# A change to a kernel

A Trainium2 kernel in raw Bass. Each change is traced through the code before it is run; then its result is given, and at the end why.

## The inputs

From the reference program:

~~~python
D_MODEL = 1024
BATCH = 1
SEQ = 256
DEPTH = 1
GRID_W = 64
CTX_LEN = 256
HEAD_DIM = 64
GLA_WIDTH = D_MODEL // 4
RWKV_WIDTH = D_MODEL // 4
SSD_WIDTH = D_MODEL - GLA_WIDTH - RWKV_WIDTH
GLA_HEADS = GLA_WIDTH // HEAD_DIM
GLA_DV = HEAD_DIM
GLA_DK = HEAD_DIM // 2
GLA_KEY_WIDTH = GLA_HEADS * GLA_DK
GLA_GATE_RANK = 16
GLA_GATE_TAU = 16.0
GLA_CHUNK = 16
RWKV_HEADS = RWKV_WIDTH // HEAD_DIM
RWKV_N = HEAD_DIM
RWKV_DECAY_RANK = 32
RWKV_A_RANK = 32
RWKV_GATE_RANK = 64
RWKV_DECAY_SCALE = 0.606531
RWKV_LN_EPS = 64e-5
SSD_HEADS = SSD_WIDTH // HEAD_DIM
SSD_P = HEAD_DIM
SSD_N = 128
SSD_GROUPS = 2
SSD_CONV = 4
SSD_CHUNK = 64
N_EXPERTS = 32
TOP_K = 4
D_FF = D_MODEL
SWIGLU_LIMIT = 7.0
SWIGLU_ALPHA = 1.702
NORM_EPS = 1e-6
GLA_COLS = 2 * GLA_KEY_WIDTH + 2 * GLA_WIDTH + 2 * GLA_GATE_RANK
RWKV_COLS = 3 * RWKV_WIDTH + 2 * RWKV_DECAY_RANK + RWKV_A_RANK + RWKV_GATE_RANK
SSD_XBC = SSD_WIDTH + 2 * SSD_GROUPS * SSD_N
IN_COLS = GLA_COLS + RWKV_COLS + SSD_COLS
~~~

The reference program's inputs, by name, type and shape:

~~~text
x: float32 [1, 256, 1024]
c: float32 [1, 1024]
ctx: float32 [1, 256, 1024]
c_ctx: float32 [1024]
w_ada: float32 [1, 1024, 6144]
b_ada: float32 [1, 6144]
norm1_g: float32 [1, 1024]
norm2_g: float32 [1, 1024]
w_in: float32 [1, 1024, 3280]
gla_gate_w: float32 [1, 2, 16, 128]
gla_gate_b: float32 [1, 2, 128]
gla_norm_g: float32 [1, 4, 64]
rw_mu: float32 [1, 2, 928]
rw_w0: float32 [1, 2, 256]
rw_w2: float32 [1, 2, 32, 256]
rw_a0: float32 [1, 256]
rw_a2: float32 [1, 32, 256]
rw_g2: float32 [1, 64, 256]
rw_kk: float32 [1, 256]
rw_ka: float32 [1, 256]
rw_rk: float32 [1, 4, 64]
rw_lnx_g: float32 [1, 4, 64]
rw_lnx_b: float32 [1, 4, 64]
ssd_conv_w: float32 [1, 4, 1024]
ssd_conv_b: float32 [1, 1024]
ssd_dt_bias: float32 [1, 2, 8]
ssd_a_log: float32 [1, 2, 8]
ssd_d: float32 [1, 8]
ssd_norm_g: float32 [1, 512]
w_out: float32 [1, 1024, 1024]
router_w: float32 [1, 1024, 32]
router_b: float32 [1, 32]
moe_w_gu: float32 [1, 32, 1024, 2048]
moe_b_gu: float32 [1, 32, 2048]
moe_w_down: float32 [1, 32, 1024, 1024]
moe_b_down: float32 [1, 32, 1024]
final_norm_g: float32 [1024]
~~~

## The kernel

This version passes the check below. Parts that the changes do not touch are left out, as marked.

~~~python
from contextlib import ExitStack
import concourse.bass as bass
import numpy as np
from concourse import mybir
from concourse.alu_op_type import AluOpType as ALU
F32 = mybir.dt.float32
I32 = mybir.dt.int32
ACT = mybir.ActivationFunctionType
P = 128
D, L, NT = 1024, 256, 512
KD = D // P
GRID_W = 64
# ... lines 13 to 15 left out
WORDS = 53152
# ... lines 17 to 22 left out
GLA0, RW0, SSD0, DT0 = 0, 800, 1728, 3264
(C_ID, C_TI, C_ONE, C_TIB, C_TX, C_TXB, C_BTI, C_BTX, C_BTIB, C_BTXB, C_HEAD) = range(11)
# ... lines 25 to 31 left out
def constants():
    u, t = np.arange(P)[:, None], np.arange(P)[None, :]
    same = u // 64 == t // 64
    blocks = [u == t, u <= t, u >= 0 * t, u >= t, u < t, u > t, (u <= t) & same, (u < t) & same,
              (u >= t) & same, (u > t) & same, same]
    for b in NC_LEVELS:
        blocks.append((u // (2 * b) == t // (2 * b)) & (u // b % 2 != t // b % 2))
    blocks.append(2.0 * (u == t))
    v = np.arange(2 * P)[None, :]
    wide = (u // 32 == v // 64)
    last = np.zeros((P, P))
    last[:, :64] = np.arange(64)
    last[:, 64] = np.arange(P) % E
    last[:, 65] = (np.arange(P) // E + 1) * SLOTS
    last[:, 66] = last[:, 65]
    last[:, 80:96] = u % 32 == np.arange(16)[None, :]
    last[:, 96:128] = u % 32 == np.arange(32)[None, :]
    small = np.zeros((P, 3 * P))
    r, q = u % 64, np.arange(64)[None, :]
    for i, m in enumerate((r < q, r > q, r <= q, r >= q, r == q)):
        small[:, 64 * i:64 * i + 64] = m
    return np.ascontiguousarray(np.concatenate([np.broadcast_to(b, (P, P)) for b in blocks] + [wide, last, small], 1),
                                dtype=np.float32)
class Rounds:
    def __init__(self, table, full, free):
        self.full, self.free, self.at = full, free, {}
# ... lines 58 to 65 left out
    def claim(self, pe, name):
        g, _, before, _ = self.at[name]
        if before > 0:
            pe.wait_ge(self.free[g], before)
    def filled(self, name, ins):
        ins.then_inc(self.full[self.at[name][0]], 1)
    def arrived(self, eng, name):
        g, value, _, _ = self.at[name]
        eng.wait_ge(self.full[g], value)
    def drained(self, name, ins):
        ins.then_inc(self.free[self.at[name][0]], 1)
    def partly(self, eng, name, parts):
        g, _, before, _ = self.at[name]
        eng.wait_ge(self.free[g], before + parts)
    def emptied(self, eng, name):
        g, _, _, after = self.at[name]
        eng.wait_ge(self.free[g], after)
# ... lines 83 to 98 left out
W_GROUPS = [(SSD0 + 1024, 512, ("B", "C")), (SSD0 + 512, 512, ("xs0", "xs1")), (SSD0, 512, ("z0", "z1")),
            (0, 512, ("gq", "gv")), (512, 288, ("og", "lg")), (RW0, 512, ("rr", "rk")), (RW0 + 512, 416, ("rv", "low"))]
ADA_AFTER = (1, 1, 1, 1, 2, 1, 1, 0, 2, 1, 2, 1, 1, 1)
RECIP_AT = 3
# ... lines 103 to 109 stand in the diff
        t += [("gz", 0, 1)] if n == "rk" else []
        t.append((n, (i + 1) % 3, 1))
    for i in (1, 2):
        t += [(f"ada{i}", 3, 1), (f"mt{i}", 3, 1)]
# ... lines 114 to 187 left out
def hybrid_block(nc, a):
    with ExitStack() as ctx:
        sem = lambda name: ctx.enter_context(nc.semaphore(name))
        arena = ctx.enter_context(nc.sbuf_tensor("arena", [P, WORDS], F32))
        ints = ctx.enter_context(nc.sbuf_tensor("ints", [P, 2 * EXTRA + 8], I32))
        PS = ctx.enter_context(nc.psum_tensor("PS", [P, 8, 512], F32))
        class Area:
            def __init__(self, start, end):
                self.at, self.end = start, end
            def take(self, *shape):
                n = int(np.prod(shape))
                ap = arena[:, self.at:self.at + n]
                self.at += n
                assert self.at <= self.end, (self.at, self.end, shape)
                if len(shape) == 2:
                    ap = ap.rearrange("p (a b) -> p a b", a=shape[0])
                if len(shape) == 3:
                    ap = ap.rearrange("p (a b c) -> p a b c", a=shape[0], b=shape[1])
                if len(shape) == 4:
                    ap = ap.rearrange("p (a b c d) -> p a b c d", a=shape[0], b=shape[1], c=shape[2])
# ... lines 208 to 226 stand in the diff
            slots[s] = keep.take(2048)
        big0 = keep.at - 4096
        u_area = Area(keep.at, WORDS)
# ... lines 230 to 235 left out
        xtok, hT = None, None
        tail = Area(WORDS - 8192, WORDS)
        xtok, hT = tail.take(4, D), tail.take(KD, NT)
# ... lines 239 to 245 stand in the diff
        dtk = sb_.take(4, 16)
        adt, wct, cumc = sb_.take(4, 16), sb_.take(2, 16), sb_.take(4, 16)
# ... lines 248 to 328 left out
        bdn = arena[:, glu_at:glu_at + D]
        ring_start = [slots[q] for q in (0, 6, 8, 10, 2, 4)] + [xT.rearrange("p k t -> p (k t)"), h2T.rearrange("p k t -> p (k t)")]
        ring = [arena[:, ap.offset:ap.offset + 4096] for ap in ring_start]
        full = [sem(f"pair_full{g}") for g in range(4)]
        free = [sem(f"pair_free{g}") for g in range(4)]
        R = Rounds(round_table(), full, free)
# ... lines 335 to 349 stand in the diff
        conv_init, conv_silu = named("conv_init conv_silu")
        dt_abs, dt_exp, dt_ready, ctx_w, xw_ready = named("dt_abs dt_exp dt_ready ctx_w xw_ready")
# ... lines 352 to 360 left out
        sel_ready, selw_ready, gathered, hg_ready, glu_ready, sig_ready, act_ready = named(
            "sel_ready selw_ready gathered hg_ready glu_ready sig_ready act_ready")
# ... lines 363 to 369 stand in the diff
        def o_of(h):
            return h % 2 * 2 + h // 2
# ... lines 372 to 376 left out
        def small_mask(i, *shape):
            m = C[:, C_SMALL:C_SMALL + 3, :].rearrange("p a b -> p (a b)")[:, 64 * i:64 * i + 64]
            for _ in shape:
                m = m.unsqueeze(1)
            return m.to_broadcast([P, *shape, 64])
# ... lines 382 to 388 left out
            return Nv[d][:, d, :, :] if i == 1 else Sh[d][:, i - 2, :, :]
        def chunk_of(i, d):
# ... lines 391 to 397 stand in the diff
        for i, (name, _) in enumerate(PROJ):
            used += [("in", g) for g, (_, _, names) in enumerate(W_GROUPS) if names[-1] == name]
            used += [("ada", n_ada + j) for j in range(ADA_AFTER[i])]
            n_ada += ADA_AFTER[i]
        loads += [streamed(kind, n) for kind, n in (("in", 0), ("in", 1), ("ada", 8), ("ada", 9))]
        loads += [streamed(kind, n + 2) for kind, n in used if n + 2 < (len(W_GROUPS) if kind == "in" else 24)]
        loads += [(2 + n, 1, "out", n) for n in range(4)]
        base = [0] * 14
        holder = [None] * 14
        place, before = {}, {}
        for s, width, kind, n in loads:
            before[kind, n] = sorted({h for h in holder[s:s + width] if h})
            base[s] += 1
# ... lines 411 to 424 stand in the diff
            q = PER * i + s
            return q % RING, m * 3 + q // RING
        def extra_at(j, s):
            return s, j + E * PER // RING
        block = ctx.enter_context(nc.Block())
        @block.sync
        def _(sp):
# ... lines 432 to 481 stand in the diff
            sp.dma_start(bdn[0:E, 0:D], a["moe_b_down"][0]).then_inc(late_in, 16)
            def load_slot(r, e, s):
                src = gu_k[bass.ds(e, 1), s, :, :] if s < 4 else dn_k[bass.ds(e, 1), s - 4, :, :]
                sp.dma_start(ring[r], src.rearrange("a p c -> p (a c)")).then_inc(ring_full[r], 16)
            for q in range(PER * GROUP):
                r, used = q % RING, q // RING
                if used:
                    sp.wait_ge(ring_free[r], used)
                elif r in (4, 5):
                    for x in range(2):
                        sp.wait_ge(slot_free[2 * r - 6 + x], base[2 * r - 6 + x])
                elif r == 6:
                    R.emptied(sp, "n2")
                    sp.wait_ge(h2_ready, 1)
                    R.emptied(sp, "xk0")
                    R.emptied(sp, "xk1")
                elif r == 7:
                    R.arrived(sp, "m5")
                    R.arrived(sp, "fg")
                    R.emptied(sp, "hk0")
                    R.emptied(sp, "hk1")
                load_slot(r, q // PER, q % PER)
            with sp.Fori(1, E // GROUP) as m:
                for i in range(GROUP):
                    for s in range(PER):
                        r, used = ring_at(m, i, s)
                        sp.wait_ge(ring_free[r], used)
                        load_slot(r, m * GROUP + i, s)
            R.emptied(sp, "lst")
            extra = sp.value_load(ints[0:1, 0:1], min_val=0, max_val=EXTRA)
            with sp.If(extra > 0):
                with sp.Fori(0, extra) as j:
                    e = sp.value_load(ints[0:1, bass.ds(j + 8, 1)], min_val=0, max_val=E - 1)
                    for s in range(PER):
                        r, used = extra_at(j, s)
                        sp.wait_ge(ring_free[r], used)
                        load_slot(r, e, s)
            for i in range(2):
                sp.wait_ge(out_ready, i + 1)
                sp.dma_start(a["out"][0, i * P:(i + 1) * P, :], xk[:, i, :]).then_inc(out_done, 16)
# ... lines 522 to 531 stand in the diff
                ins.then_inc(pool_step, 1)
                steps[0] += 1
# ... lines 534 to 536 left out
            for i, b in enumerate((P,) + NC_LEVELS):
# ... lines 538 to 600 left out
            pool.memset(ibase, 0.0).then_inc(zeroed, 1)
        @block.scalar
        def _(act):
            steps = [0]
            def step(ins):
                ins.then_inc(act_step, 1)
                steps[0] += 1
# ... lines 608 to 647 stand in the diff
            act.wait_ge(squares1, 4)
            for i in range(4):
# ... lines 650 to 657 left out
            R.drained("dtp", act.copy(dt_quarters, pair("dtp", 512)))
            conv = {"B": (BT, 4, NT), "C": (CT, 6, L), "xs0": (xsT[:, 0:2, :], 0, NT), "xs1": (xsT[:, 2:4, :], 2, NT)}
            def conv_start(name):
                dst, tile, n = conv[name]
                R.arrived(act, name)
                for j in range(2):
                    act.activation(dst[:, j, :], pair(name)[:, 512 * j:512 * j + n], ACT.Identity,
                                   bias=pc[:, 88 + 60 + tile + j:88 + 61 + tile + j],
                                   scale=pc[:, 88 + 28 + 16 + tile + j:88 + 29 + 16 + tile + j]).then_inc(conv_init, 1)
            def conv_end(name):
                dst, _, n = conv[name]
                R.emptied(act, name)
                act.activation(dst, dst, ACT.Silu).then_inc(conv_silu, 1)
# ... lines 671 to 675 left out
            conv_start("xs1")
            conv_end("xs0")
# ... lines 678 to 684 stand in the diff
            for q in range(2):
# ... lines 686 to 690 left out
            step(act.copy(KQ[:, 0, :], pair("gq")[:, 512 + L:1024]))
            R.drained("gq", act.copy(gkc, pair("gq")[:, 512:512 + L]))
            R.arrived(act, "gv")
            R.drained("gv", act.copy(gvT.rearrange("p a b -> p (a b)"), pair("gv")))
# ... lines 695 to 702 left out
            R.drained("xst0", act.copy(xtk[:, 0:2, :].rearrange("p a b -> p (a b)"), pair("xst0")))
            R.arrived(act, "xst1")
            R.drained("xst1", act.copy(xtk[:, 2:4, :].rearrange("p a b -> p (a b)"), pair("xst1")))
# ... lines 706 to 708 left out
            R.drained("gk", act.copy(gkt.rearrange("p a b -> p (a b)"), pair("gk", 256)))
            R.arrived(act, "gvt")
            R.drained("gvt", act.copy(gvk.rearrange("p a b -> p (a b)"), pair("gvt")))
            R.arrived(act, "gc")
            R.drained("gc", act.copy(gcum.rearrange("p a b -> p (a b)"), pair("gc", 512)))
# ... lines 714 to 716 left out
            R.drained("Bt", act.copy(Btok[:, :, :].rearrange("p a b -> p (a b)"), pair("Bt", 512)))
# ... lines 718 to 721 left out
            for h in range(8):
# ... lines 723 to 742 left out
                if h == 7:
                    R.arrived(act, "rg")
                    R.drained("rg", act.copy(rgt.rearrange("p a b -> p (a b)"), pair("rg", 512)))
# ... lines 746 to 755 left out
            R.drained("rvt", act.copy(Vt.rearrange("p a b -> p (a b)"), pair("rvt")))
# ... lines 757 to 768 left out
            def tokens_out(s):
                for d in range(2):
                    name = f"bk{s}{d}"
                    Q.arrived(act, name)
                    Q.drained(name, act.copy(bt[d][:, s % 2].rearrange("p x k -> p (x k)"), bank(name)))
                for d in range(2):
                    name = f"at{s}{d}"
                    Q.arrived(act, name)
                    Q.drained(name, act.copy(Z[d][:, s % 2, :, 1, :].rearrange("t (p c) k -> t c p k", p=2),
                                             bank(name, 256).rearrange("t (c p k) -> t c p k", c=2, p=2)))
            def values_out(s):
                for d in range(2):
                    name = f"bv{s}{d}"
                    Q.arrived(act, name)
                    Q.drained(name, act.copy(Z[d][:, s % 2, :, 0, :], bank(name, 256).rearrange("t (o v) -> t o v", o=4)))
            def solved_out(s):
                for d in range(2):
                    name = f"qg{s}{d}"
                    Q.arrived(act, name)
                    Q.drained(name, act.copy(QG[d].rearrange("t o x k -> t (o x k)"), bank(name)))
            def updates_out(s):
                for d in range(2):
# ... lines 791 to 794 left out
                    Q.drained(name, act.copy(Nv[d], banks(name, 128)))
# ... lines 796 to 826 left out
            R.drained("m5", act.copy(m5r, pair("m5")))
            R.arrived(act, "fg")
            R.drained("fg", act.copy(fgr, pair("fg")))
# ... lines 830 to 832 left out
            R.drained("xk0", act.copy(xk[:, 0, :], pair("xk0")))
            R.arrived(act, "xk1")
            R.drained("xk1", act.copy(xk[:, 1, :], pair("xk1")))
# ... lines 836 to 844 left out
            R.drained("hk0", act.copy(by_parity(h2k[:, 0, :]), in_pairs(pair("hk0"))))
            R.arrived(act, "hk1")
            R.drained("hk1", act.copy(by_parity(h2k[:, 1, :]), in_pairs(pair("hk1"))))
            act.wait_ge(rt_max, 1)
            act.activation(rt1, rt1, ACT.Exp).then_inc(rt_exp, 1)
            def copy_gathered(half, count, buffer, bank):
                act.wait_ge(gathered, count)
                act.copy(hg[:, buffer, 4 * half:4 * half + 4, :].rearrange("p k t -> p (k t)"), PS[:, bank, :]).then_inc(hg_ready, 1)
# ... lines 853 to 855 left out
            def copy_actT(n, half, src):
                act.wait_ge(actT_done, n * 2 + (half + 1))
                act.copy(actT[:, 2 * half:2 * half + 2].rearrange("p a b c -> p (a b c)"), src).then_inc(actT_ready, 1)
            def copy_selT(n, buffer):
                act.wait_ge(selT_done, n + 1)
                act.copy(SW[:, buffer, :], PS[:, 3, 0:L]).then_inc(sw_ready, 1)
            def expert(m, i, gathers):
# ... lines 863 to 872 left out
                act.copy(ye, PS[:, 3, :]).then_inc(ye_ready, 1)
            def extra_expert(j):
                n = j + E
                act.wait_ge(gathered, j + (E + 1))
                act.copy(hg[:, 0, 0:4, :].rearrange("p k t -> p (k t)"), PS[:, 2, :]).then_inc(hg_ready, 1)
# ... lines 878 to 884 left out
                act.copy(ye, PS[:, 3, :]).then_inc(ye_ready, 1)
# ... lines 886 to 904 left out
        def level_out(dve, i, step, settle):
            for part, h0 in (("a", 0), ("b", 2)):
# ... lines 907 to 910 left out
                src = level_blocks(i, part)
                if i == 1:
                    ins = dve.tensor_copy(blocks[:, :, 1:3, :], src)
                else:
                    mask = Cb(C_LEVEL + i - 2).bitcast(I32).unsqueeze(1).unsqueeze(1).to_broadcast([P, 2, 2, P])
                    ins = dve.copy_predicated(blocks[:, :, 0:4:3, :], mask, src)
                R.drained(f"l{i}{part}", ins)
        @block.vector
        def _(dve):
            steps = [0]
            def step(ins):
                ins.then_inc(vec_step, 1)
                steps[0] += 1
            def settle():
                dve.wait_ge(vec_step, steps[0])
# ... lines 926 to 936 stand in the diff
            dve.tensor_scalar(small[:, 4:8], small[:, 0:4], 1.0 / D, EPS, ALU.mult, ALU.add).then_inc(var1, 1)
            dve.wait_ge(root_ready, 1)
            run(dve.reciprocal(small[:, 12:16], small[:, 8:12]))
            dve.wait_ge(ident_in, 16)
            for i in range(4):
                dve.tensor_scalar(diagR[:, i, :], Cb(C_ID), small[:, 12 + i:13 + i], None, ALU.mult).then_inc(diag_ready, 1)
            def modulation(i):
                R.arrived(dve, f"ada{i}")
                if i:
                    R.arrived(dve, f"mt{i - 1}")
                R.drained(f"ada{i}", dve.tensor_copy(modrow, pair(f"ada{i}", 512)))
                R.arrived(dve, f"mt{i}")
                R.drained(f"mt{i}", dve.tensor_tensor(
                    mod[:, 16 * i:16 * i + 16, :].rearrange("p (j c) s -> p j c s", j=4),
                    pair(f"mt{i}", 512).rearrange("p (c j r) -> p j c r", c=4, j=4)[:, :, :, 0:2],
                    pc[:, 16 * i:16 * i + 16].rearrange("p (j c) -> p j c", j=4).unsqueeze(3).to_broadcast([P, 4, 4, 2]), ALU.add))
                R.emptied(dve, f"mt{i}")
            modulation(0)
            dve.scalar_tensor_tensor(out=A1, in0=mod[:, 8:16, :], scalar=1.0,
                                     in1=pc[:, 64:72].unsqueeze(2).to_broadcast([P, 8, 2]),
                                     op0=ALU.add, op1=ALU.mult).then_inc(mod_ready, 1)
            dve.wait_ge(mod_ready, 1)
            for i in range(4):
# ... lines 960 to 963 left out
                ins = dve.tensor_scalar(hT[:, k, L:NT], pair(f"h{i}")[:, 512 + L:1024], A1[:, k, 0:1], mod[:, k, 0:1],
# ... lines 965 to 971 stand in the diff
            for b in range(2):
                step(dve.tensor_copy(dcol[64 * b:64 * b + 64, :], dall[64 * b:64 * b + 64, b:8:2]))
# ... lines 974 to 976 left out
            def add_neighbours(dst, src, n, taps, name, last):
                work = []
                for off, wgt in taps:
                    for d_, s_ in zip(rows_of(dst, n), rows_of(src, n)):
                        w = d_.shape[2]
                        lo, hi = max(0, -off), w - max(0, off)
                        work.append((d_[:, :, lo:hi], s_[:, :, lo + off:hi + off], wgt))
                for i, (d_, s_, wgt) in enumerate(work):
# ... lines 985 to 990 left out
            for i, name in enumerate(("B", "C", "xs0", "xs1")):
                dst, tile, n = conv[name]
# ... lines 993 to 1021 left out
            for i, name in enumerate(("rr", "rk", "rv", "low")):
                R.arrived(dve, name)
                for j, (dst, m, n) in enumerate(shifted[name]):
                    c = 2 * i + j
                    src = pair(name)[0:m, 512 * j:512 * j + n]
# ... lines 1027 to 1092 left out
            def gather_heads(q):
                R.arrived(dve, f"yp{q}")
                R.drained(f"yp{q}", dve.scalar_tensor_tensor(out=cat[:, 4 + q, :], in0=xsT[:, q, L:NT], scalar=dcol[:, q:q + 1],
# ... lines 1096 to 1263 left out
            def outputs_out(s):
                for d in range(2):
# ... lines 1266 to 1271 left out
                    dst = oT[:, :, cols].rearrange("p c (q t) -> p q c t", q=2)
# ... lines 1273 to 1312 left out
            flat = lambda ap: ap.rearrange("p a b -> p (a b)")
            R.drained("rm", dve.scalar_tensor_tensor(out=flat(oT), in0=pair("rm", 512), scalar=-1.0 / 64, in1=flat(oT), op0=ALU.mult, op1=ALU.add))
            R.emptied(dve, "rm")
            dve.tensor_tensor(osq, flat(oT), flat(oT), ALU.mult).then_inc(squares_ready, 1)
# ... lines 1317 to 1320 left out
            run(dve.tensor_tensor(flat(oT), flat(oT), bon_tmp, ALU.mult))
# ... lines 1322 to 1328 left out
            for j in range(8):
                step(dve.tensor_scalar(dg[:, j, :], Cb(C_ID), mod[:, 40 + j, 0:1], None, ALU.mult))
                ins = dve.tensor_scalar(dg[:, 8 + j, :], Cb(C_ID), pc[:, 80 + j:81 + j], None, ALU.mult)
                if j < 7:
                    step(ins)
# ... lines 1334 to 1339 stand in the diff
                                                   in1=xT[:, k, :], op0=ALU.mult, op1=ALU.add)
                    if j < 3:
# ... lines 1342 to 1346 left out
            dve.tensor_tensor(sq2, flat(xT), flat(xT), ALU.mult).then_inc(squares_ready, 1)
            R.arrived(dve, "n2")
            R.drained("n2", dve.tensor_scalar(r2, pair("n2", L), 1.0 / D, EPS, ALU.mult, ALU.add))
            dve.wait_ge(root_ready, 3)
            run(dve.reciprocal(r2, r2))
            for k in range(KD):
                dve.scalar_tensor_tensor(out=h2T[:, k, :], in0=xT[:, k, :], scalar=A2[:, k:k + 1], in1=r2,
                                         op0=ALU.mult, op1=ALU.mult).then_inc(h2_scaled, 1)
            R.arrived(dve, "rt")
            R.drained("rt", dve.tensor_tensor(lgt, pair("rt", 64).rearrange("p (a b) -> p a b", a=2), rbb.unsqueeze(1).to_broadcast([P, 2, E]), ALU.add))
# ... lines 1357 to 1367 left out
            src, dst = rt4, spos
            for sh in (1, 2, 4, 8, 16):
                step(dve.tensor_tensor(dst[:, :, sh:E], src[:, :, sh:E], src[:, :, 0:E - sh], ALU.add))
                run(dve.tensor_copy(dst[:, :, 0:sh], src[:, :, 0:sh]))
                src, dst = dst, src
# ... lines 1373 to 1399 left out
            dve.wait_ge(zeroed, 2)
# ... lines 1401 to 1477 left out
            dve.tensor_scalar(small[:, 16:18], small[:, 16:18], 1.0 / D, EPS, ALU.mult, ALU.add).then_inc(f_var, 1)
# ... lines 1479 to 1483 left out
        def _(pe):
            owed = []
            def mm(out, lhsT, rhs, start=True, stop=True, skip=False):
                ins = pe.matmul(out, lhsT, rhs, start=start, stop=stop, skip_group_check=skip)
                return ins
            def pay(ins):
                if owed:
                    ins.then_inc(owed.pop(0), 1)
                return ins
            def stay_busy(name, n):
                for _ in range(n):
# ... lines 1495 to 1511 stand in the diff
                if n % 8 == 0:
                    R.claim(pe, f"ada{i}")
# ... lines 1514 to 1525 stand in the diff
            def modulation_columns(i):
                R.emptied(pe, f"ada{i}")
                R.claim(pe, f"mt{i}")
                for c in range(4):
                    ins = pe.transpose(pair(f"mt{i}")[:, c * P:c * P + P], modrow[:, c * P:c * P + P], ident)
# ... lines 1531 to 1536 left out
                if n >= 4:
                    stay_busy("h0", BUSY_ADA)
# ... lines 1539 to 1545 stand in the diff
                    k = 2 * i + j
                    for t in range(4):
                        ins = mm(pair(f"h{i}")[:, 512 * j + t * P:512 * j + t * P + P], xtok[:, t, k * P:k * P + P], diagR[:, t, :])
                        if not (j == 1 and t == 3):
                            pay(ins)
                R.filled(f"h{i}", ins)
# ... lines 1552 to 1558 stand in the diff
                ins = mm(pair("dtp")[32 * j:32 * j + 32, 0:512], w, hT[:, k, :], start=k < 4, stop=k >= 4, skip=True)
            R.filled("dtp", ins)
            pe.wait_ge(consts_in, 16)
# ... lines 1562 to 1566 left out
            tiles, n_ada, n_name = dict(PROJ), 8, 0
            for g, (c0, w, names) in enumerate(W_GROUPS):
                s, nth = place["in", g]
                wt = w_in_tile(g)
                pe.wait_ge(slot_full[s], 16 * nth)
                for name in names:
                    R.claim(pe, name)
                    work = tiles[name]
                    for j, (col, m, lat) in enumerate(work):
                        n = L if lat else NT
                        for k in range(KD):
                            ins = mm(pair(name)[0:m, 512 * j:512 * j + n], wt[:, k, col - c0:col - c0 + m], hT[:, k, NT - n:NT],
# ... lines 1579 to 1596 left out
            pe.wait_ge(consts_in, 16)
# ... lines 1598 to 1727 left out
            for i in range(9):
                if i:
                    pe.wait_ge(lk_ready, i)
                src = KQ if i == 0 else lk[:, (i - 1) % 2, :].rearrange("p (x t) -> p x t", x=2)
                for part, h0 in (("a", 0), ("b", 2)):
                    R.claim(pe, f"l{i}{part}")
                    for s in range(2):
                        t = 1 - s if i == 1 else s
                        for hh in range(2):
                            rows = slice(32 * (h0 + hh), 32 * (h0 + hh) + 32)
# ... lines 1738 to 1805 left out
            def tokens(s):
# ... lines 1807 to 1977 left out
            def project(i, tiles_k):
                for k in tiles_k:
                    s, nth = place["out", k // 2]
                    if i == 0 and k % 2 == 0:
                        pe.wait_ge(slot_full[s], 16 * nth)
# ... lines 1983 to 2064 left out
            def scatter(buffer, ts, last=False):
                for t in ts:
                    for half in range(2):
                        rows = slice(64 * half, 64 * half + 64)
# ... lines 2069 to 2169 left out
                    extra_expert(j)
            pe.wait_ge(ye_ready, extra + (E + 1))
# ... lines 2172 to 2188 stand in the diff
    aps["out"] = nc.dram_tensor("out_0", (1, L, D), F32, kind="ExternalOutput").ap()
    hybrid_block(nc, aps)
    return run_bass_kernel_spmd(nc, [arrays], core_ids=[0]).results[0]["out_0"]
~~~

## The check

Each version is built for the chip and then run in the instruction-level simulator with its race detector on. The run must end, and the outputs must be finite and agree with the reference within bounds. A version can fail by a data race, a semaphore race, a deadlock, NaN or inf, wrong values, a read of memory that it has not written, or a refusal by the build. The simulator fills memory that was never written with NaN and refuses most reads of bytes that still belong to an earlier tile.

## Change 1, to the kernel above

~~~diff
--- before.py
+++ after.py
@@ -103,7 +103,7 @@
 BUSY_ADA = 5
 TILE_ORDER = ((0, 1, 2, 3), (1, 0, 3, 2))
 def round_table():
-    t = [("x0", 0, 1), ("x1", 1, 1), ("prm", 2, 1), ("ada0", 3, 1), ("mt0", 0, 1)]
+    t = [("ada0", 3, 1), ("mt0", 0, 1)]
     t += [(f"h{i}", i % 2 + 2, 2) for i in range(4)]
     t += [("dtp", 0, 1), ("dt", 1, 1)]
     for i, (n, _) in enumerate(PROJ):
@@ -208,19 +208,22 @@
                 return ap
         keep = Area(0, WORDS)
         C = keep.take(C_N, P)
-        pc = keep.take(162)
+        prm = keep.take(170)
+        pc, dall = prm[:, 0:162], prm[:, 162:170]
+        mats_at = keep.at
         w0b, gbb = keep.take(512), keep.take(256)
         dtb, alog, rbb = keep.take(16), keep.take(16), keep.take(E)
         W2A, gwb, g2w = keep.take(512), keep.take(256), keep.take(256)
         dtw_at = keep.at
         dtw, rtw = keep.take(KD, 16), keep.take(KD, E)
+        mats = arena[:, mats_at:keep.at]
         dtw_and_next = arena[:, dtw_at:dtw_at + KD * 16 + 16]
         csil = keep.take(KD, 32)
         modrow = keep.take(512)
         mod = keep.take(48, 2)
         A1, A2 = keep.take(KD, 2), keep.take(KD)
         small = keep.take(64)
-        muc, dall, dcol = keep.take(8), keep.take(8), keep.take(4)
+        muc, dcol = keep.take(8), keep.take(4)
         xT, cat = keep.take(KD, L), keep.take(KD, L)
         slots = [None] * 14
         for s in (2, 3, 4, 5, 0, 1):
@@ -239,7 +242,6 @@
         for s in range(2):
             slots[12 + s] = hT.rearrange("p k t -> p (k t)")[:, 2048 * s:2048 * s + 2048]
         sa = Area(scratch0, WORDS - 8192)
-        prow = sa.take(2, P)
         diagR = sa.take(4, P)
         sb_ = Area(scratch0, WORDS - 8192 + 4096)
         xtk, Btok = sb_.take(4, 512), sb_.take(2, 256)
@@ -335,15 +337,15 @@
         bank_full = [sem(f"bank_full{g}") for g in range(8)]
         bank_free = [sem(f"bank_free{g}") for g in range(8)]
         Q = Rounds(rwkv_round_table(), bank_full, bank_free)
+        named = lambda names: [sem(n) for n in names.split()]
         ident_in = sem("ident_in")
-        consts_in, rows_in, x_in, mats_in = sem("consts_in"), sem("rows_in"), sem("x_in"), sem("mats_in")
+        consts_in, params_in, x_in, mats_in, xT_in = named("consts_in params_in x_in mats_in xT_in")
         late_in = sem("late_in")
         zeroed = sem("zeroed")
         slot_full = {s: sem(f"slot_full{s}") for s in (0, 1, 2, 3, 4, 5, 12, 13)}
         ring_full = [sem(f"ring_full{r}") for r in range(RING)]
         ring_free = [sem(f"ring_free{r}") for r in range(RING)]
         slot_free = {s: sem(f"slot_free{s}") for s in (0, 1, 2, 3, 4, 5, 12, 13)}
-        named = lambda names: [sem(n) for n in names.split()]
         vec_step, act_step, moe_vec = named("vec_step act_step moe_vec")
         pool_step, kk_norm = named("pool_step kk_norm")
         silu_c, squares1, var1, root_ready, diag_ready, mod_ready = named("silu_c squares1 var1 root_ready diag_ready mod_ready")
@@ -363,7 +365,6 @@
         ye_ready, selT_done, sw_ready, scattered, y_init = named("ye_ready selT_done sw_ready scattered y_init")
         actT_done, actT_ready, te_ready, extra_pos = named("actT_done actT_ready te_ready extra_pos")
         y_read, f_sq, f_var, out_ready, out_done = named("y_read f_sq f_var out_ready out_done")
-        N_ROWS, N_MATS = 22, 18
         def pair(name, n=1024):
             g = R.group(name)
             return PS[:, 2 * g:2 * g + 2, :].rearrange("p a b -> p (a b)")[:, 0:n]
@@ -391,7 +392,7 @@
             return i % 2 if d == 0 else 1 - i % 2
         def Cb(i, n=1):
             return C[:, i:i + n, :].rearrange("p a b -> p (a b)")
-        loads = [(n if n < 6 else n + 6, 1, "ada", n) for n in range(8)]
+        loads = [(s, 2, "ada", 2 * m) for m, s in enumerate((0, 2, 4, 12))]
         def streamed(kind, n):
             return (2 * ((n + 1) % 2), 2, "in", n) if kind == "in" else (4 + n % 2, 1, "ada", n)
         used, n_ada = [], 8
@@ -411,14 +412,14 @@
             place[kind, n] = (s, base[s])
             for q in range(s, s + width):
                 holder[q] = (s, base[s])
+        for n in range(0, 8, 2):
+            place["ada", n + 1] = place["ada", n]
         def w_in_tile(n):
             s = place["in", n][0]
             lo = {0: big0, 2: big0 - 8192}[s]
             w = W_GROUPS[n][1]
             return arena[:, lo:lo + KD * w].rearrange("p (k c) -> p k c", k=KD)
-        w_ada_k = a["w_ada"][0].rearrange("(k p) c -> k p c", p=P)
-        w_in_k = a["w_in"][0].rearrange("(k p) c -> p k c", p=P)
-        w_out_k = a["w_out"][0].rearrange("(k p) c -> p k c", p=P)
+        w_in_at = [sum(P * KD * w for _, w, _ in W_GROUPS[:g]) for g in range(len(W_GROUPS))]
         gu_k = a["moe_w_gu"][0].rearrange("e (j p i) c -> e j p (i c)", p=P, i=2)
         dn_k = a["moe_w_down"][0].rearrange("e (j p i) c -> e j p (i c)", p=P, i=4)
         def ring_at(m, i, s):
@@ -432,50 +433,38 @@
             def slot_wait(kind, n):
                 for s, count in before[kind, n]:
                     sp.wait_ge(slot_free[s], count)
-            sp.dma_start(Cb(C_ID), a["consts"][:, 0:P]).then_inc(ident_in, 16)
-            sp.dma_start(xtok[:, 0:2, :], a["ctx"][0].rearrange("(i p) d -> p i d", p=P)).then_inc(x_in, 16)
-            sp.dma_start(xtok[:, 2:4, :], a["x"][0].rearrange("(i p) d -> p i d", p=P)).then_inc(x_in, 16)
             def load_ada(n):
                 s = place["ada", n][0]
                 slot_wait("ada", n)
-                sp.dma_start(slots[s], w_ada_k[n % 8, :, n // 8 * 2048:n // 8 * 2048 + 2048]).then_inc(slot_full[s], 16)
+                if n < 8:
+                    first = arena[:, slots[s].offset:slots[s].offset + 4096]
+                    sp.dma_start(first, a["ada_first"][n // 2].rearrange("p k c -> p (k c)")).then_inc(slot_full[s], 16)
+                else:
+                    sp.dma_start(slots[s], a["ada_rest"][n - 8]).then_inc(slot_full[s], 16)
+            sp.dma_start(prm, a["params"]).then_inc(params_in, 16)
+            sp.dma_start(Cb(C_ID), a["consts"][:, 0:P]).then_inc(ident_in, 16)
+            for n in (0, 2, 4):
+                load_ada(n)
+            sp.dma_start(xtok, a["tokens"]).then_inc(x_in, 16)
+            load_ada(6)
+            sp.dma_start(mats, a["mats"]).then_inc(mats_in, 16)
             sp.dma_start(Cb(1, C_N - 1), a["consts"][:, P:]).then_inc(consts_in, 16)
-            sp.wait_ge(rows_in, 16 * N_ROWS)
-            for n in range(8):
-                load_ada(n)
-            sp.wait_ge(zeroed, 1)
-            def mats(dst, src):
-                sp.dma_start(dst, src).then_inc(mats_in, 16)
-            def spread(dst, src):
-                mats(dst, src.partition_broadcast(P))
-            for d in range(2):
-                spread(w0b[:, 256 * d:256 * d + 256], a["rw_w0"][0, d, :])
-                spread(gbb[:, P * d:P * d + P], a["gla_gate_b"][0, d, :])
-                spread(dtb[:, 8 * d:8 * d + 8], a["ssd_dt_bias"][0, d, :])
-                spread(alog[:, 8 * d:8 * d + 8], a["ssd_a_log"][0, d, :])
-                mats(W2A[32 * d:32 * d + 32, 256 * d:256 * d + 256], a["rw_w2"][0, d])
-                mats(gwb[16 * d:16 * d + 16, P * d:P * d + P], a["gla_gate_w"][0, d])
-            spread(rbb, a["router_b"][0])
-            spread(dall, a["ssd_d"][0])
-            mats(W2A[64:96, 0:256], a["rw_a2"][0])
-            mats(g2w[0:64, :], a["rw_g2"][0])
-            mats(dtw[:, :, :], a["w_in"][0].rearrange("(k p) c -> p k c", p=P)[:, :, DT0:DT0 + 16])
-            mats(rtw[:, :, :], a["router_w"][0].rearrange("(k p) c -> p k c", p=P))
-            for s, _, kind, n in loads[8:]:
+            for s, _, kind, n in loads[4:]:
                 if kind == "in":
-                    c0, w, _ = W_GROUPS[n]
+                    size = KD * W_GROUPS[n][1]
                     slot_wait("in", n)
-                    sp.dma_start(w_in_tile(n), w_in_k[:, :, c0:c0 + w]).then_inc(slot_full[s], 16)
+                    sp.dma_start(w_in_tile(n).rearrange("p k c -> p (k c)"), a["w_in"][w_in_at[n]:w_in_at[n] + P * size].rearrange("(p x) -> p x", p=P))\
+                        .then_inc(slot_full[s], 16)
                 elif kind == "ada":
                     load_ada(n)
+            sp.dma_start(xT, a["xT"]).then_inc(xT_in, 16)
             sp.wait_ge(gla_done, 1)
             for n in range(4):
                 if n == 2:
                     sp.wait_ge(rw_in, 8)
                 s = place["out", n][0]
                 slot_wait("out", n)
-                sp.dma_start(slots[s].rearrange("p (k c) -> p k c", k=2), w_out_k[:, 2 * n:2 * n + 2, :])\
-                    .then_inc(slot_full[s], 16)
+                sp.dma_start(slots[s], a["w_out"][n]).then_inc(slot_full[s], 16)
             sp.wait_ge(cat_ready, 1)
             for x in range(2):
                 sp.dma_start(bgrow[32 * x:32 * x + E, :], a["moe_b_gu"][0, :, FF * x:FF * x + FF]).then_inc(late_in, 16)
@@ -522,10 +511,7 @@
             sp.wait_ge(out_done, 32)
         @block.gpsimd
         def _(pool):
-            pool.memset(csil, 0.0)
-            pool.memset(prow[:, :, :], 0.0)
-            pool.memset(W2A[0:64, :], 0.0)
-            pool.memset(gwb[0:32, :], 0.0).then_inc(zeroed, 1)
+            pool.memset(csil, 0.0).then_inc(zeroed, 1)
             B = lambda i: pc[:, 88 + i:89 + i]
             steps = [0]
             def run(ins):
@@ -608,40 +594,13 @@
             def settle():
                 act.wait_ge(act_step, steps[0])
             act.wait_ge(zeroed, 1)
-            ra_, rb_ = prow[:, 0, :], prow[:, 1, :]
-            def rows(dst, src):
-                act.dma_start(dst, src).then_inc(rows_in, 16)
-            rows(ra_[0:48, :], a["b_ada"][0].rearrange("(r p) -> r p", p=P))
-            rows(ra_[48:56, :], a["c"][0].rearrange("(r p) -> r p", p=P))
-            rows(ra_[56:64, :], a["c_ctx"].rearrange("(r p) -> r p", p=P))
-            rows(ra_[64:72, :], a["norm1_g"][0].rearrange("(r p) -> r p", p=P))
-            rows(ra_[72:80, :], a["norm2_g"][0].rearrange("(r p) -> r p", p=P))
-            rows(ra_[80:88, :], a["final_norm_g"].rearrange("(r p) -> r p", p=P))
-            for i in range(2):
-                mu = a["rw_mu"][0, i, :]
-                rows(rb_[8 * i:8 * i + 6, :], mu[0:768].rearrange("(r p) -> r p", p=P))
-                rows(rb_[8 * i + 6:8 * i + 7, 0:96], mu[768:864].rearrange("(r p) -> r p", r=1))
-                rows(rb_[8 * i + 7:8 * i + 8, 0:64], mu[864:928].rearrange("(r p) -> r p", r=1))
-            rows(rb_[16:18, :], a["rw_a0"][0].rearrange("(r p) -> r p", p=P))
-            rows(rb_[18:20, :], a["rw_kk"][0].rearrange("(r p) -> r p", p=P))
-            rows(rb_[20:22, :], a["rw_ka"][0].rearrange("(r p) -> r p", p=P))
-            rows(rb_[22:24, :], a["rw_rk"][0].rearrange("(r b) n -> r (b n)", b=2))
-            rows(rb_[24:26, :], a["rw_lnx_g"][0].rearrange("(r b) n -> r (b n)", b=2))
-            rows(rb_[26:28, :], a["rw_lnx_b"][0].rearrange("(r b) n -> r (b n)", b=2))
-            rows(rb_[28:60, :], a["ssd_conv_w"][0].rearrange("j (t p) -> (j t) p", p=P))
-            rows(rb_[60:68, :], a["ssd_conv_b"][0].rearrange("(r p) -> r p", p=P))
-            rows(rb_[68:72, :], a["ssd_norm_g"][0].rearrange("(r p) -> r p", p=P))
-            rows(rb_[72:74, :], a["gla_norm_g"][0].rearrange("(r b) n -> r (b n)", b=2))
-            R.emptied(act, "prm")
+            act.wait_ge(params_in, 16)
             act.activation(csil[:, :, 0:2].rearrange("p k s -> p s k"), pc[:, 48:64].rearrange("p (s k) -> p s k", s=2), ACT.Silu)\
                .then_inc(silu_c, 1)
-            act.wait_ge(x_in, 32)
+            act.wait_ge(x_in, 16)
             for i in range(4):
                 act.activation((cat, xsT)[i // 2].rearrange("p k t -> p (k t)")[:, 1024 * (i % 2):1024 * (i % 2) + 1024], xtok[:, i, :], ACT.Square,
                                accum_out=small[:, i:i + 1]).then_inc(squares1, 1)
-            for i in range(2):
-                R.arrived(act, f"x{i}")
-                R.drained(f"x{i}", act.copy(xT[:, 4 * i:4 * i + 4, :].rearrange("p a b -> p (a b)"), pair(f"x{i}")))
             act.wait_ge(var1, 1)
             act.activation(small[:, 8:12], small[:, 4:8], ACT.Sqrt).then_inc(root_ready, 1)
             act.wait_ge(mod_ready, 1)
@@ -678,7 +637,7 @@
             conv_end("xs1")
             act.wait_ge(dt_abs, 1)
             step(act.activation(dtmp[:, 1, :], dtmp[:, 0, :], ACT.Exp))
-            act.wait_ge(mats_in, 16 * N_MATS)
+            act.wait_ge(mats_in, 16)
             act.activation(ea, alog, ACT.Exp).then_inc(dt_exp, 1)
             settle()
             act.activation(dtmp[:, 2, :], dtmp[:, 1, :], ACT.Ln, bias=1.0).then_inc(dt_exp, 1)
@@ -926,11 +885,8 @@
             def run(ins):
                 step(ins)
                 settle()
-            R.arrived(dve, "prm")
-            step(dve.tensor_copy(pc[:, 0:88], pair("prm")[:, 0:88]))
-            R.drained("prm", dve.tensor_copy(pc[:, 88:162], pair("prm")[:, 128:202]))
             B = lambda i, n=1: pc[:, 88 + i:88 + i + n]
-            R.emptied(dve, "prm")
+            dve.wait_ge(params_in, 16)
             run(dve.tensor_tensor(muc, B(0, 8), B(8, 8), ALU.add))
             step(dve.tensor_scalar(muc, muc, -1.0, 1.0, ALU.mult, ALU.add))
             dve.wait_ge(squares1, 4)
@@ -965,7 +921,7 @@
                                         ALU.mult, ALU.add)
                 R.drained(f"h{i}", ins)
             R.arrived(dve, "dt")
-            dve.wait_ge(mats_in, 16 * N_MATS)
+            dve.wait_ge(mats_in, 16)
             R.drained("dt", dve.tensor_tensor(dtk, pair("dt", 64).rearrange("p (a b) -> p a b", a=4),
                                               dtb.unsqueeze(1).to_broadcast([P, 4, 16]), ALU.add))
             R.emptied(dve, "dt")
@@ -1334,6 +1290,7 @@
             ins.then_inc(dg_ready, 1)
             for i in range(2):
                 R.arrived(dve, f"w{i}")
+                dve.wait_ge(xT_in, 16)
                 for j in range(4):
                     k = 4 * i + j
                     ins = dve.scalar_tensor_tensor(out=xT[:, k, :], in0=pair(f"w{i}")[:, L * j:L * j + L], scalar=mod[:, 16 + k, 0:1],
@@ -1495,17 +1452,6 @@
                     pe.matmul(pair(name)[:, 0:P], Cb(C_ID), Cb(C_ONE), start=True, stop=True)
             ident = Cb(C_ID)
             pe.wait_ge(ident_in, 16)
-            pe.wait_ge(x_in, 32)
-            for i in range(2):
-                R.claim(pe, f"x{i}")
-                for j in range(4):
-                    k = 4 * i + j
-                    for t in range(2):
-                        ins = pe.transpose(pair(f"x{i}")[:, L * j + t * P:L * j + t * P + P], xtok[:, 2 + t, k * P:k * P + P], ident)
-                R.filled(f"x{i}", ins)
-            pe.wait_ge(rows_in, 16 * N_ROWS)
-            pe.transpose(pair("prm")[:, 0:88], prow[0:88, 0, :], ident[0:88, 0:88])
-            R.filled("prm", pe.transpose(pair("prm")[:, 128:202], prow[0:74, 1, :], ident[0:74, 0:74]))
             pe.wait_ge(silu_c, 1)
             def modulation(n):
                 i = n // 8
@@ -1514,12 +1460,14 @@
                 s, nth = place["ada", n]
                 pe.wait_ge(slot_full[s], 16 * nth)
                 for j in range(4):
-                    ins = mm(pair(f"ada{i}")[32 * j:32 * j + 32, 0:512], csil[:, n % 8, :], slots[s][:, 512 * j:512 * j + 512],
+                    at = slots[s].offset + 512 * j + (2048 * (n % 2) if n < 8 else 0)
+                    ins = mm(pair(f"ada{i}")[32 * j:32 * j + 32, 0:512], csil[:, n % 8, :], arena[:, at:at + 512],
                              start=n % 8 == 0, stop=n % 8 == 7, skip=True)
                     if j < 3:
                         pay(ins)
                 if n % 8 < 7:
-                    ins.then_inc(slot_free[s], 1)
+                    if n >= 8 or n % 2:
+                        ins.then_inc(slot_free[s], 1)
                 else:
                     R.filled(f"ada{i}", ins)
                     owed.append(slot_free[s])
@@ -1539,7 +1487,7 @@
             modulation_columns(0)
             stay_busy("h0", 2 * BUSY_ADA)
             pe.wait_ge(diag_ready, 4)
-            pe.wait_ge(x_in, 32)
+            pe.wait_ge(x_in, 16)
             for i in range(4):
                 R.claim(pe, f"h{i}")
                 for j in range(2):
@@ -1552,7 +1500,7 @@
             for i in range(4):
                 R.emptied(pe, f"h{i}")
             R.claim(pe, "dtp")
-            pe.wait_ge(mats_in, 16 * N_MATS)
+            pe.wait_ge(mats_in, 16)
             for k in range(KD):
                 j = k % 4
                 w = dtw_and_next[:, 16 * k:16 * k + 32]
@@ -2172,17 +2120,51 @@
             pe.wait_ge(sw_ready, extra + (E + 1))
             for t in range(2):
                 scatter(1, (t,), last=True).then_inc(scattered, 1)
-_INS = ["x", "c", "ctx", "c_ctx", "w_ada", "b_ada", "norm1_g", "norm2_g", "w_in", "gla_gate_w", "gla_gate_b", "gla_norm_g",
-        "rw_mu", "rw_w0", "rw_w2", "rw_a0", "rw_a2", "rw_g2", "rw_kk", "rw_ka", "rw_rk", "rw_lnx_g", "rw_lnx_b",
-        "ssd_conv_w", "ssd_conv_b", "ssd_dt_bias", "ssd_a_log", "ssd_d", "ssd_norm_g", "w_out", "router_w", "router_b",
-        "moe_w_gu", "moe_b_gu", "moe_w_down", "moe_b_down", "final_norm_g"]
+_KEPT = ["moe_w_gu", "moe_b_gu", "moe_w_down", "moe_b_down"]
+def lay_out(inputs):
+    one = {name: np.asarray(value)[0] for name, value in inputs.items() if name not in ("c", "c_ctx", "final_norm_g")}
+    rows = lambda v: np.asarray(v).reshape(-1, P)
+    def padded(v):
+        r = np.zeros((1, P), np.float32)
+        r[0, :v.shape[0]] = v
+        return r
+    columns = [rows(one["b_ada"]), rows(inputs["c"]), rows(inputs["c_ctx"]), rows(one["norm1_g"]), rows(one["norm2_g"]),
+               rows(inputs["final_norm_g"])]
+    for mu in one["rw_mu"]:
+        columns += [rows(mu[0:768]), padded(mu[768:864]), padded(mu[864:928])]
+    columns += [rows(one[n]) for n in ("rw_a0", "rw_kk", "rw_ka", "rw_rk", "rw_lnx_g", "rw_lnx_b", "ssd_conv_w", "ssd_conv_b",
+                                       "ssd_norm_g", "gla_norm_g")]
+    spread = lambda v: np.broadcast_to(np.asarray(v).reshape(1, -1), (P, np.asarray(v).size))
+    params = np.concatenate([np.concatenate(columns, 0).T, spread(one["ssd_d"])], 1)
+    by_rows = lambda w: w.reshape(KD, P, -1).transpose(1, 0, 2)
+    w2a, gw, g2 = np.zeros((P, 512), np.float32), np.zeros((P, 256), np.float32), np.zeros((P, 256), np.float32)
+    for d in range(2):
+        w2a[32 * d:32 * d + 32, 256 * d:256 * d + 256] = one["rw_w2"][d]
+        gw[16 * d:16 * d + 16, P * d:P * d + P] = one["gla_gate_w"][d]
+    w2a[64:96, 0:256] = one["rw_a2"]
+    g2[0:64] = one["rw_g2"]
+    w_in, w_ada = one["w_in"], one["w_ada"]
+    flat = lambda w: by_rows(w).reshape(P, -1)
+    mats = np.concatenate([spread(one["rw_w0"]), spread(one["gla_gate_b"]), spread(one["ssd_dt_bias"]), spread(one["ssd_a_log"]),
+                           spread(one["router_b"]), w2a, gw, g2, flat(w_in[:, DT0:DT0 + 16]), flat(one["router_w"])], 1)
+    tokens = np.concatenate([one["ctx"], one["x"]], 0).reshape(4, P, D).transpose(1, 0, 2)
+    xT = one["x"].T.reshape(KD, P, L).transpose(1, 0, 2)
+    ada = by_rows(w_ada)
+    laid = dict(consts=constants(), params=params, mats=mats, tokens=tokens, xT=xT,
+                ada_first=np.stack([ada[:, 2 * m:2 * m + 2, 0:2048] for m in range(4)]),
+                ada_rest=np.stack([ada[:, n % 8, n // 8 * 2048:n // 8 * 2048 + 2048] for n in range(8, 24)]),
+                w_in=np.concatenate([flat(w_in[:, c0:c0 + w]).reshape(-1) for c0, w, _ in W_GROUPS]),
+                w_out=by_rows(one["w_out"]).reshape(P, 4, 2 * D).transpose(1, 0, 2))
+    laid = {name: np.ascontiguousarray(value, dtype=np.float32) for name, value in laid.items()}
+    for name in _KEPT:
+        laid[name] = np.ascontiguousarray(inputs[name])
+    return laid
 def kernel(**inputs):
     import concourse.bacc as bacc
     from concourse.bass_utils import run_bass_kernel_spmd
     nc = bacc.Bacc("TRN2", target_bir_lowering=False, num_devices=1)
     arrays, aps = {}, {}
-    sent = {name: np.ascontiguousarray(inputs[name]) for name in _INS}
-    sent["consts"] = constants()
+    sent = lay_out(inputs)
     for name, value in sent.items():
         arrays[f"in_{name}"] = value
         aps[name] = nc.dram_tensor(f"in_{name}", value.shape, mybir.dt.from_np(value.dtype), kind="ExternalInput").ap()
~~~

### Trace

1. Hunks in order.
 - `round_table`: x0, x1, prm leave pair groups 0, 1, 2.
 - `keep` layout: `prm` of 170 words holds `pc` and `dall`; `mats` spans w0b to rtw.
 - `prow` goes, so `diagR` starts at scratch0.
 - Semaphores: rows_in out, params_in and xT_in in, `named` moved up; N_ROWS and N_MATS removed.
 - First ada loads become four double-width loads, with `place` copied to odd n; `w_in_at` added.
 - SP block: new loads and order. Pool: one memset. ACT: row DMAs and x copies removed.
 - mats waits become 16; DVE drops the prm copies and waits on params_in, then on xT_in at `w{i}`.
 - PE drops the transposes; modulation addressing and slot_free change.
 - Host `lay_out`.

2. Rounds. Is a removed name still used? The printed uses of x0, x1 and prm on PE, ACT and DVE all leave with the diff. ada0 is first in group 3, mt0 in 0, h0 in 2, dt in 1. `claim` skips the wait when `before` is 0, and the values come from the table. h1 in group 3 still follows the two drains of ada0's round, through its claim. Consistent.

3. Layout. Old words: pc 162, plus dall 8 later. New: 170 at the front, and 8 fewer later. The total is equal, so slots, big0 and tail keep their places. `mats` words: 512+256+16+16+32+512+256+256+128+256 = 2240. Host: w0 512, gate_b 256, dt_bias 16, a_log 16, router_b 32, w2a 512, gw 256, g2 256, DT 8*16=128, router 8*32=256, also 2240 and in the same order. `dtw_and_next` at k=7 reads 16 words of rtw, inside the same DMA and behind `pe.wait_ge(mats_in, 16)`.

4. Does diagR at scratch0 meet a write? It was at +256..+768 and is now 0..512. `xtk` shares it and is written by ACT after xst0 is filled, which PE issues after the `h{i}` matmuls that read diagR. Matmuls complete in program order by the Trainium skill's TensorE page. Pool's early loop at lines 534 to 600 is left out; its targets are not visible.

5. Slot bookkeeping. Loads: (0,2,ada0), (2,2,ada2), (4,2,ada4), (12,2,ada6), giving places (0,1), (2,1), (4,1), (12,1), with odd n copied. Next, in0 has s=2 and before {(2,1)}; in1 has s=0 and before {(0,1)}; ada8 has s=4 and before {(4,1)}; ada9 has s=5 and holder[5]=(4,1), so it waits slot_free[4]>=1 and its place is (5,1). PE increments with `if n >= 8 or n % 2`: slot 0 at n=1, slot 2 at n=3, slot 4 at n=5. Each is on the last matmul of the odd half, after both halves are read. n=7 goes to `owed` with slot_free[12], which no printed line waits on.

6. Do the later counts hold? A middle trip: ada10 at slot 4 waits slot_free[4]>=2, given by ada8. At the ring, r=4 waits slots 2 and 3 for base. base[2] = 1 pair + 4 in + 1 out = 6. base[3] = 1 (out) rather than 2; the only free on slot 3 is now the out one. base[5] = 8 ada + 1 out, matched likewise. The wait and increment code for in and out tiles is partly unseen but takes (s, nth) from `place`. No stall follows. A slot_full never has two DMAs in flight, since each reload waits for the PE read of the earlier load.

7. Addresses. `slots` is taken in the order 2,3,4,5,0,1, so 0-1, 2-3 and 4-5 are adjacent; 12-13 are the halves of hT. `arena[:, offset:offset+4096]` spans each pair. PE reads offset + 512j + 2048*(n%2), last n=7, j=3: 3584+512 = 4096, the exact end. hT is written by DVE and ACT after mod_ready, behind ada0 filled on n=7's last matmul, so the slot 12 data is finished with.

8. DMA shapes. ada_first[m] is (128,2,2048), flattened to 4096. ada_rest[n-8] is (128,2048), n to 23, columns to 6144. w_in is flat: `w_in_at[n]` is the sum of 128*8*w, each piece viewed as (128, 8w), and the tile's k c merges back. w_out reshapes (128,8,1024) to (128,4,2048), then transposes to (4,128,2048), with k pairs 2n and 2n+1 adjacent. tokens is (128,4,1024), ctx first. xT is (128,8,256), k-major, the same as the old transposes. All agree.

9. params columns: 48+8+8+8+8+8 = 88, then 16 for mu (padded with zeros as prow was), a0 at 16, kk 18, ka 20, rk 22, lnx_g 24, lnx_b 26, conv_w 28..60, conv_b 60..68, ssd_norm 68, gla_norm 72..74. The transpose gives (128,162), and `spread(ssd_d)` fills 162..170. Same indices as before.

10. Who reads pc and dall first? ACT waits params_in before the Silu; DVE waits it before `muc`. Pool reads pc through `B` in unseen lines. The old pc came from DVE, so Pool needed a dependency downstream of DVE work, and DVE's work now follows its params_in wait. csil: memset, then zeroed 1, then ACT, then silu_c, then PE. The zeros of W2A and gwb now come from the host.

11. xT. ACT no longer fills it; the DMA is issued before `sp.wait_ge(gla_done, 1)`. The printed readers start at `in1=xT[:, k, :]`, behind `dve.wait_ge(xT_in, 16)`. Was xT scratch for another engine? The old code kept x there from the start, so no; the Square output goes to cat and xsT. Ring 6 later overwrites it after h2_ready, downstream of DVE.

12. Does the later consts DMA expose a read? `stay_busy` reads `Cb(C_ONE)`, block 2, which belongs to consts_in. It is called for n>=4 and after columns(0), before the printed `pe.wait_ge(consts_in, 16)` that follows dtp. Formerly consts were issued before the ada loads, now after ada6 and mats. Issue order never proved completion (the Trainium skill's DMA page: two DMAs through one engine are not ordered), so the passing kernel needed a wait of its own under the race detector. Lines 1531 to 1536 are left out. Such a wait would still hold: SP has no wait before that DMA, so it cannot deadlock. This stays the least visible point.

13. Other waits. x_in goes to 16 with one DMA, read by ACT and PE behind it. DVE and PE both wait ident_in. Pool's zeroed reaches 2 as before. SP no longer waits on rows or zeroed, and its first writes hit areas with no earlier user. Semaphores rise by one net.

14. Weighing. No fault follows from printed lines. The riskiest new access is DVE reading xT, closed by `dve.wait_ge(xT_in, 16)`; next comes the double slot load, closed by the free on odd n. What remains is the unseen consts wait before stay_busy and unseen Pool lines. The forecast is that the version passes.

Verdict before the run: it passes the check (chance of passing: 85 in 100).

### Result

The version read memory that it had not written, or went out of bounds.

~~~text
RuntimeError: Attempt to read data for sbuf tensor arena (id: 6) accessed memory that's uninitialized
~~~

## Trying a fix

The message reports an uninitialized read of `arena` (id 6); it names neither instruction nor address. The likely reader is `stay_busy`, which streams `Cb(C_ONE)`, block 2. `ident_in` covers block 0 only, and the printed `pe.wait_ge(consts_in, 16)` comes after `dtp`. Before the change the constants DMA preceded all ada loads on the sync queue, so a full `slot_full` count could imply it had landed: by the Trainium skill's DMA page, an engine's semaphore write follows its earlier writes. The change issues it after `load_ada(6)` and `mats`, so `modulation(4)` can finish first. Step 12 raised this point, then assumed an unseen wait. A repair can order PE's read after `consts_in`; a wait inside `stay_busy` serves every call and keeps the new load order.

~~~diff
--- before.py
+++ after.py
@@ -1449,4 +1449,5 @@
                 return ins
             def stay_busy(name, n):
+                pe.wait_ge(consts_in, 16)
                 for _ in range(n):
                     pe.matmul(pair(name)[:, 0:P], Cb(C_ID), Cb(C_ONE), start=True, stop=True)
~~~

Block 2 is written by the DMA that raises `consts_in` to 16, so every `stay_busy` matmul now follows it. SP meets no unsatisfied wait before that DMA: the four first ada loads have no earlier holders, so the new wait cannot deadlock. It consumes no count and takes no space. The remaining risk is another unordered reader in left-out lines, perhaps on Pool, or a fault that this read hid; the layout arithmetic makes this less likely. Chance of passing: 84 in 100.

The patched version passed the check.

The run bears out that the constants had not landed when `stay_busy` read block 2, though not which call made the read. The new wait also holds back all later PE work, and lines 1531 to 1536 are left out; in the printed PE lines before the wait on `consts_in`, only `stay_busy` reads block 2. The patched version was not run on a chip. The wait cures the fault by ordering the read behind the DMA that writes block 2. It gives up an overlap: PE's modulation work after the first such call now also waits for the constants, which stand behind `ada6` and `mats`. Another mend is printed: `stay_busy` could stream `Cb(C_ID)` in place of `Cb(C_ONE)`, since `pe.wait_ge(ident_in, 16)` already covers that block and the product is discarded.

## Why change 1 failed

The rule is the simulator's: it refuses most reads of unwritten memory, a matmul's operand as here among them. Before the change no printed wait ahead of the first `stay_busy` call named these bytes; in the printed lines, only the place of the constants ahead of the ada loads, together with PE's waits on `slot_full`, protected them.

On a chip the product is discarded: the `h0` matmuls use `start=True` and overwrite the same columns, and TensorE matmuls complete in program order. Stale operands would not reach an output.

The trace in hindsight. Step 12 reached the exact read and then closed it wrongly. It assumed that "the passing kernel needed a wait of its own under the race detector" and placed that wait in lines it had not read. A pass in the simulator proves no such wait: the old kernel could rest on the constants being issued before the ada loads. The printed `pe.wait_ge(consts_in, 16)` follows `stay_busy("h0", 2 * BUSY_ADA)`; an earlier wait would make it redundant, which is a hint and no proof, since the code repeats this wait later. The same step had noted that the DMA moved behind `ada6` and `mats`, while the load of `ada4` was issued before them. Step 14 then ranked `xT` as the riskiest access, although `xT` has a printed wait. Step 12 also said "Issue order never proved completion". Issue order alone does not, but the full semaphore count of a later DMA on the same queue does where that DMA uses every engine that the earlier one used, because each engine's semaphore write follows its earlier writes. Step 2 has a smaller slip: one drain of `ada0` is printed, not two; nothing turned on it.

To carry over. When a change reorders loads or deletes waits, find for every read of the loaded bytes, including matmuls whose result is discarded, the semaphore wait that covers them. If a read was covered only by waiting on a later DMA's semaphore, check that the change keeps the needed DMA ahead of that one on the same queue, and that the later one uses every engine that the needed one uses; if it does not, the read needs another wait that covers it, or has to go or to take bytes that a wait already covers.
